# A change to a kernel

A Trainium2 kernel in raw Bass. Each change is traced through the code before it is run; then its result is given, and at the end why.

## The inputs

From the reference program:

~~~python
D_MODEL = 1024
BATCH = 1
SEQ = 1024
DEPTH = 1
GLA_HEADS = 4
GLA_DK = D_MODEL // 2 // GLA_HEADS
GLA_DV = D_MODEL // GLA_HEADS
GLA_GATE_RANK = 16
GLA_TAU = 16.0
GLA_CHUNK = 64
MLA_HEADS = 8
MLA_NOPE = 128
MLA_ROPE = 64
MLA_V = 128
MLA_Q_RANK = 384
MLA_KV_RANK = 256
ROPE_THETA = 10000.0
Q_BLOCK = 128
N_BRANCHES = 2
N_EXPERTS = 16
EC_CAPACITY = 2
EXPERT_FF = 1024
EPS = 1e-6
IN_SPLITS = (
    GLA_HEADS * GLA_DK,
    GLA_HEADS * GLA_DK,
    GLA_HEADS * GLA_DV,
    GLA_HEADS * GLA_DV,
    GLA_GATE_RANK,
    GLA_GATE_RANK,
    MLA_Q_RANK,
    MLA_KV_RANK,
    MLA_ROPE,
    N_BRANCHES * D_MODEL,
)
IN_WIDTH = sum(IN_SPLITS)
kernel_name = "hybrid_gla_mla_expert_choice_block"
_drawn_inputs = setup_inputs
def setup_inputs(seed: int = 0) -> dict:
    key = jax.random.key(seed)
    ks = jax.random.split(key, 24)
    def w(k, shape, fan_in):
        return jax.random.normal(k, shape, jnp.float32) * (fan_in ** -0.5)
    def gain(k, n):
        return 1.0 + 0.02 * jax.random.normal(k, (n,), jnp.float32)
    hq = MLA_NOPE + MLA_ROPE
    return {
        "x": jax.random.normal(ks[0], (BATCH, SEQ, D_MODEL), jnp.float32),
        "positions": jnp.tile(jnp.arange(SEQ, dtype=jnp.int32)[None, :], (BATCH, 1)),
        "g_mix": gain(ks[1], D_MODEL),
        "w_in": w(ks[2], (D_MODEL, IN_WIDTH), D_MODEL),
        "gla_wa2_f": w(ks[3], (GLA_GATE_RANK, GLA_HEADS * GLA_DK), GLA_GATE_RANK),
        "gla_ba_f": 0.1 * jax.random.normal(ks[4], (GLA_HEADS * GLA_DK,), jnp.float32),
        "gla_wa2_b": w(ks[5], (GLA_GATE_RANK, GLA_HEADS * GLA_DK), GLA_GATE_RANK),
        "gla_ba_b": 0.1 * jax.random.normal(ks[6], (GLA_HEADS * GLA_DK,), jnp.float32),
        "gla_onorm": gain(ks[7], GLA_DV),
        "w_gla_out": w(ks[8], (GLA_HEADS * GLA_DV, D_MODEL), GLA_HEADS * GLA_DV),
        "mla_q_norm": gain(ks[9], MLA_Q_RANK),
        "w_uq": w(ks[10], (MLA_Q_RANK, MLA_HEADS * hq), MLA_Q_RANK),
        "mla_kv_norm": gain(ks[11], MLA_KV_RANK),
        "w_ukv": w(ks[12], (MLA_KV_RANK, MLA_HEADS * (MLA_NOPE + MLA_V)), MLA_KV_RANK),
        "q_head_norm": gain(ks[13], hq),
        "k_head_norm": gain(ks[14], hq),
        "w_mla_out": w(ks[15], (MLA_HEADS * MLA_V, D_MODEL), MLA_HEADS * MLA_V),
        "w_o": w(ks[16], (D_MODEL, D_MODEL), D_MODEL),
        "g_ffn": gain(ks[17], D_MODEL),
        "w_router": w(ks[18], (D_MODEL, N_EXPERTS), D_MODEL),
        "w_gate_e": w(ks[19], (N_EXPERTS, D_MODEL, EXPERT_FF), D_MODEL),
        "w_up_e": w(ks[20], (N_EXPERTS, D_MODEL, EXPERT_FF), D_MODEL),
        "w_down_e": w(ks[21], (N_EXPERTS, EXPERT_FF, D_MODEL), EXPERT_FF),
    }
def setup_inputs(seed=0):
    import zlib
    import numpy as np
    out = dict(_drawn_inputs(seed))
    spreads = {}
    factors = {'g_mix': 2.991,
     'gla_ba_f': 3.733,
     'gla_ba_b': 4.099,
     'gla_onorm': 5.076,
     'mla_q_norm': 8.0,
     'mla_kv_norm': 8.0,
     'q_head_norm': 8.0,
     'k_head_norm': 8.0,
     'g_ffn': 3.82}
    for name, (base, spread) in spreads.items():
        noise = np.random.default_rng([zlib.crc32(name.encode()), seed]).standard_normal(out[name].shape)
        drawn = base * np.exp(spread * noise) if base else spread * noise
        out[name] = __import__('jax').numpy.asarray(drawn.astype(out[name].dtype))
    for name, factor in factors.items():
        out[name] = (out[name] * factor).astype(out[name].dtype)
    return out
~~~

## The kernel

This version passes the check below. Parts that the changes do not touch are left out, as marked.

~~~python
import math
from contextlib import ExitStack
import numpy as np
import concourse.bass as bass
from concourse import mybir
P = 128
F32 = mybir.dt.float32
F32R = mybir.dt.float32r
I32 = mybir.dt.int32
U32 = mybir.dt.uint32
ALU = mybir.AluOpType
ACT = mybir.ActivationFunctionType
AX = mybir.AxisListType.X
S = 1024
D = 1024
NT = S // P
KD = D // P
HALF = 512
# ... lines 19 to 23 left out
MH, NOPE, ROPE, MV = 8, 128, 64, 128
HQ = NOPE + ROPE
# ... lines 26 to 48 left out
Q4 = 4
# ... lines 50 to 125 left out
    def wait(self, n=None):
# ... lines 127 to 134 left out
def hybrid_layer(nc, x, positions, g_mix, w_in, gla_wa2_f, gla_ba_f, gla_wa2_b, gla_ba_b, gla_onorm,
# ... lines 136 to 156 left out
    with ExitStack() as ctx:
        def sb_in(stack, name, shape, dt=F32):
            return stack.enter_context(nc.sbuf_tensor(name, shape, dt))
# ... lines 160 to 182 left out
        with mix_mem:
# ... lines 184 to 210 left out
            with early_mem:
                mla_mem = ExitStack()
                with mla_mem:
# ... lines 214 to 216 left out
                        ckvT = sb_in(whole_mem, "ckvT", [P, KVR // P, S])
                    ckvT_hi = sb_in(mla_mem, "ckvT_hi", [P, KVR // P, S], F32R)
                    k_rot = sb_in(mla_mem, "k_rot", [P, NT, ROPE])
                    cos_t = sb_in(mla_mem, "cos_t", [P, NT, RH])
                    sin_t = sb_in(mla_mem, "sin_t", [P, NT, RH])
                    freq = sb_in(mla_mem, "freq", [P, RH])
                    q_cos = sb_in(mla_mem, "q_cos", [P, NT, RH])
                    q_sin = sb_in(mla_mem, "q_sin", [P, NT, RH])
                    w_uq_h = sb_in(mla_mem, "w_uq_h", [P, QR // P, HQ])
                    w_ukv_h = sb_in(mla_mem, "w_ukv_h", [P, KVR // P, NOPE + MV])
                    lat_mem = ExitStack()
                    with lat_mem:
                        w_lat_hi = sb_in(lat_mem, "w_lat_hi", [P, KD, LAT], F32R)
                        w_lat_lo = sb_in(lat_mem, "w_lat_lo", [P, KD, LAT], F32R)
                        hT = sb_in(lat_mem, "hT", [P, KD, S])
                        xs = sb_in(lat_mem, "xs", [P, NT, D])
                        lat_r = xs[:, :, 0:LAT]
                        xT_hi = sb_in(lat_mem, "xT_hi", [P, 2, KD, P], F32R)
                        xT_lo = sb_in(lat_mem, "xT_lo", [P, 2, KD, P], F32R)
                        sq_a = sb_in(lat_mem, "sq_a", [P, D])
                        pos_i = sb_in(lat_mem, "pos_i", [P, NT], I32)
                        pos_f = sb_in(lat_mem, "pos_f", [P, NT])
                        ang = sb_in(lat_mem, "ang", [P, NT, RH])
                        turns_f = sb_in(lat_mem, "turns_f", [P, 2, NT, RH])
                        gate_rows = sb_in(lat_mem, "gate_rows", [P, NT, 2, STACK])
                    head_mem = ExitStack()
                    with head_mem:
                        qR = sb_in(head_mem, "qR", [P, NT, HQ + ROPE])
                        kvR = sb_in(head_mem, "kvR", [P, NT, NOPE + MV])
                        kRr = sb_in(head_mem, "kRr", [P, NT, 2 * ROPE])
                        r_tmp = sb_in(head_mem, "r_tmp", [P, 2, NT // 2, RH])
                        squares = sb_in(head_mem, "squares", [P, 2, HQ])
                        qT_hi = sb_in(head_mem, "qT_hi", [P, S], F32R)
                        qT_lo = sb_in(head_mem, "qT_lo", [P, S], F32R)
                        qr_T = sb_in(head_mem, "qr_T", [P, S], F32R)
                        kT_hi = (d_hi[:, 0, :], sb_in(head_mem, "kT_hi", [P, S], F32R)[:])
                        kT_lo = (d_hi[:, 1, :], sb_in(head_mem, "kT_lo", [P, S], F32R)[:])
                        kr_T = (d_lo[:, 0, :], sb_in(head_mem, "kr_T", [P, S], F32R)[:])
# ... lines 255 to 262 stand in the diff
                        w_kv_hi = sb_in(head_mem, "w_kv_hi", [P, KVR // P, NOPE + MV], F32R)
                        w_kv_lo = sb_in(head_mem, "w_kv_lo", [P, KVR // P, NOPE + MV], F32R)
                        row_max = sb_in(head_mem, "row_max", [P, NT])
                        row_sum = sb_in(head_mem, "row_sum", [P, NT])
                        row_inv = sb_in(head_mem, "row_inv", [P, NT])
            late_mem = ExitStack()
            with late_mem:
                carry = sb_in(late_mem, "carry", [P, KD * S])
                parts_mem = ExitStack()
                with parts_mem:
                    hT_parts = sb_in(parts_mem, "hT_parts", [P, KD, 2, S], F32R)
                last_mem = ExitStack()
                with last_mem:
                    o_sums = sb_in(last_mem, "o_sums", [P, 3, KD // 2, 2, HALF], F32R)
                    pair_raw_mem = ExitStack()
                    with pair_raw_mem:
                        o_raw_odd = sb_in(pair_raw_mem, "o_raw_odd", [P, 2, S])
                    y_hi = sb_in(last_mem, "y_hi", [P, 3, HALF], F32R)
                    third_mem = ExitStack()
                    with third_mem:
                        sb_in(third_mem, "below_o_third", [P, 2, HALF])
                        o_third = sb_in(third_mem, "o_third", [P, HALF])
                    y_lo = sb_in(last_mem, "y_lo", [P, 3, HALF], F32R)
                    y_tmp = sb_in(last_mem, "y_tmp", [P, 2, HALF])
                sb_in(late_mem, "below_gla", [P, KD * 2 * S])
                hT_hi, hT_lo = hT_parts[:, :, 0, :], hT_parts[:, :, 1, :]
                state = carry[:, 0:2 * NSC * DV].rearrange("p (d n v) -> p d n v", d=2, n=NSC)
                hT_again = carry[:, :].rearrange("p (k s) -> p k s", k=KD)
                mT = carry[:, :].rearrange("p (k s) -> p k s", k=KD)
                x1 = carry[:, :].rearrange("p (t d) -> p t d", t=NT)
                mT_hi, mT_lo = hT_hi, hT_lo
                gla_tmp = ExitStack()
                with gla_tmp:
                    out_mem = ExitStack()
                    with out_mem:
                        oaS = sb_in(out_mem, "oaS", [P, 2, S])
                    vr = sb_in(gla_tmp, "vr", [P, NT, 2 * DV])
                    qk_T = sb_in(gla_tmp, "qk_T", [P, 2, S])
                    qt = sb_in(gla_tmp, "qt", [P, 2, S])
# ... lines 302 to 418 left out
        p_tr = sem("p_tr")
        inv_ok = sem("inv_ok")
        inv_out = sem("inv_out")
        inv_in = sem("inv_in")
        pt_hi = sem("pt_hi")
        pt_lo = sem("pt_lo")
        pv_mm = sem("pv_mm")
        ob_ev = sem("ob_ev")
# ... lines 427 to 489 left out
        x1T_hi_ok = Later(pv_mm, 2 * MH)
        x1T_lo_ok = Later(ob_ev, 2 * MH)
# ... lines 492 to 544 left out
            at = (slice(None), j // 5, slice(0, HALF) if j in (0, 5) else slice(HALF, S))
            return d_hi[at], d_lo[at]
        def w_sum(p, n):
            if p < PAIRS:
                return s_raw[:, n, :]
            return stage[:, n // 2, n % 2 * HALF:n % 2 * HALF + HALF]
        def w_whole(p, j):
            if j in SUM_SLOT:
                return w_sum(p, SUM_SLOT[j])
            return d_raw[:, j // 5, 0:HALF] if j == 0 else d_raw[:, j // 5, HALF:S]
        def o_whole(n, k):
            if n == 3:
                return (o_third[:], y_tmp[:, 0, :], y_tmp[:, 1, :], y_c[:])[k]
            return (stage, o_raw_odd)[k % 2][:, n // 2, n % 2 * HALF:n % 2 * HALF + HALF]
        def o_last(k):
            return (stage, o_raw_odd)[k % 2][:, 1, HALF:S]
        def o_split(n, k):
            if n == 3:
                return oT_hi[:, k, HALF:S], oT_lo[:, k, HALF:S]
            return o_sums[:, n, k, 0, :], o_sums[:, n, k, 1, :]
        def o_operand(j, k):
            if j in (0, 1, 4):
                rows, toks = (0 if j == 0 else KD // 2) + k, slice(HALF, S) if j == 4 else slice(0, HALF)
                return oT_hi[:, rows, toks], oT_lo[:, rows, toks]
            return o_split({2: 0, 3: 3, 5: 2, 6: 1}[j], k)
        def t_whole(n, k):
            rows = k if n < 2 else KD // 2 + k
            return hT_again[:, rows, 0:HALF] if n in (0, 2) else hT_again[:, rows, HALF:S]
        def t_split(n, k):
            if n == 3:
                return hT_parts[:, k, 0, HALF:S], hT_parts[:, k, 1, HALF:S]
            return t_parts[:, n, k, 0, :], t_parts[:, n, k, 1, :]
        def h_operand(j, k):
            if j in (0, 1, 4):
                rows, toks = (0 if j == 0 else KD // 2) + k, slice(HALF, S) if j == 4 else slice(0, HALF)
                return hT_parts[:, rows, 0, toks], hT_parts[:, rows, 1, toks]
            return t_split({2: 0, 3: 3, 5: 2, 6: 1}[j], k)
        def probs_part(tile, t, b):
            q = t % NT
# ... lines 584 to 590 stand in the diff
        @block.sync
        def _(sp):
            def load_x(t):
                sp.dma_start(xs[:, t, :], x_rows[t * P:(t + 1) * P, :]).then_inc(tile_io[t], 16)
            load_x(0)
            for j in range(4):
                sp.dma_start(w_lat_raw[:, 2 * j:2 * j + 2, :],
                             w_in_k[:, 2 * j:2 * j + 2, C_LAT:C_LAT + LAT]).then_inc(wlat_in[j], 16)
            for t in range(1, NT):
                load_x(t)
            loads = [(qn_c[:], col(mla_q_norm, QR // P)),
                     (kvn_c[:], col(mla_kv_norm, KVR // P)), (onorm_c[:], col(gla_onorm, DV // P)),
                     (qhn_c[:], col(q_head_norm[0:NOPE], 1)), (khn_c[:], col(k_head_norm[0:NOPE], 1)),
                     (qhr_b[:], spread(q_head_norm[NOPE:HQ], ROPE)), (khr_b[:], spread(k_head_norm[NOPE:HQ], ROPE)),
                     (pos_i[:], positions.rearrange("b (t p) -> p (b t)", p=P)),
                     (w_router_s[:], w_router.rearrange("(k p) e -> p k e", p=P)), (g_ffn_c[:], col(g_ffn, KD))]
            for dst, src in loads:
                sp.dma_start(dst, src, allow_slow_non_contiguous=True).then_inc(small_in, 16)
            assert len(loads) == small_loads
            def load_uq(h):
                if h:
                    sp.wait_ge(prj_mm, group_count(h - 1, 3))
                sp.dma_start(w_uq_h[:], w_uq_k[:, :, h * HQ:(h + 1) * HQ]).then_inc(w_uq_in, 16)
            def load_ukv(h):
                if h > 2:
                    sp.wait_ge(w_kv_parts.sem, w_kv_parts.at(2 * h - 4))
                elif h:
                    sp.wait_ge(prj_mm, group_count(h - 1, 7))
                sp.dma_start(w_ukv_h[:], w_ukv_k[:, :, h * (NOPE + MV):(h + 1) * (NOPE + MV)]).then_inc(w_ukv_in, 16)
            def load_dense(pieces, k, before=0):
                if not isinstance(before, int) or before + k >= 2:
                    sp.wait_ge(d_lo_ok, before + k - 1)
                for dst, src in pieces:
                    sp.dma_start(dst, src).then_inc(d_in[k % 2], 16)
            def load_gla(h, u, before=0):
                slot = d_raw[:, u % 2, :]
                if u < 2:
                    slot = slot.rearrange("p (a c) -> p a c", a=4)
                    load_dense([(slot[:, :, j * DK:(j + 1) * DK], w_in_k[:, 4 * u:4 * u + 4, bass.ds(c + h * DK, DK)])
# ... lines 630 to 636 left out
                slot = d_raw[:, k % 2, :].rearrange("p (a c) -> p a c", a=KD)
                load_dense([(slot[:, i:i + 4, :], w[:, i:i + 4, bass.ds(cb * P, P)]) for i in (0, 4)], k, before)
            def load_out(u):
                n, cols = OUT0 + u, (slice(0, HALF), slice(HALF, D))
                load_dense([(d_raw[:, n % 2, c], w_o_k[:, u % KD, c]) for c in cols], n)
            def load_a2(h):
                for d, w in enumerate((gla_wa2_f, gla_wa2_b)):
                    for row in range(0, STACK, 32):
                        sp.dma_start(w_a2[row:row + RANK, d, :], w[:, bass.ds(h * DK, DK)]).then_inc(wa_in, 16)
                for d, b in enumerate((gla_ba_f, gla_ba_b)):
                    sp.dma_start(b_a2[:, d:d + 1], b[bass.ds(h * DK, DK)].rearrange("(p a) -> p a", a=1),
                                 allow_slow_non_contiguous=True).then_inc(wa_in, 16)
            load_ukv(0)
            load_uq(0)
            sp.wait_ge(consts, 4)
            load_a2(0)
            for j in range(2):
                toks = slice(j * HALF, (j + 1) * HALF)
                sp.wait_ge(hT_ok, 8 * j + 8)
                sp.dma_start(h_dram.rearrange("k p s -> p k s")[:, :, toks], hT[:, :, toks]).then_inc(h_out, 16)
            sp.wait_ge(latT_dve, 5)
            sp.wait_ge(latT_act, 4)
            sp.dma_start(gate_dram, gateT[0:STACK].bitcast(F32)).then_inc(gate_io.sem, 16)
            load_ukv(1)
            load_uq(1)
            def store_ob(h, j):
                cols = slice(j * HALF, (j + 1) * HALF)
                sp.wait_ge(ob_ev, h * 2 + j + 1)
                sp.dma_start(ob_dram[h, :, cols], obS[:]).then_inc(ob_out, 16)
            def store_inverse(h, half):
                m = 2 * h + half
                sp.wait_ge(inv_ok, m + 1)
                if m:
                    sp.wait_ge(inv_in, 16 * m)
                sp.dma_start(inv_dram[half].rearrange("(t p) -> p t", p=P), row_inv[:, Q4 * half:Q4 * half + Q4],
                             allow_slow_non_contiguous=True).then_inc(inv_out, 16)
            def spread_inverse(h, half):
                m = 2 * h + half
                sp.wait_ge(inv_out, 16 * m + 16)
                if m and m < 2 * MH - 1:
                    sp.wait_ge(ob_out, 16 * m)
                sp.dma_start(inverse_at(h, half), spread(inv_dram[half], HALF)).then_inc(inv_in, 16)
            def load_rows(k):
                if k == 0:
                    sp.wait_ge(h_out, 32)
                    sp.wait_ge(seam_tr, MH * 8)
                else:
                    sp.wait_ge(hT_in, 16 * k)
                sp.dma_start(hT_again[:, k, :], h_dram[k]).then_inc(hT_in, 16)
            load_ukv(2)
            for i, n in STEPS:
                if (i, n) == (MH - 2, 0):
                    sp.wait_ge(prj_mm, group_count(MH - 1, 7))
                    sp.wait_ge(gate_io.sem, gate_io.at(16))
                    sp.dma_start(gateT[0:STACK].bitcast(F32), gate_dram).then_inc(gate_io.sem, 16)
                if n == 0 and i:
                    store_inverse(i - 1, 1)
                    if i == MH:
                        spread_inverse(i - 1, 1)
                if n == 2 and i:
                    store_ob(i - 1, 0)
                    if i < MH:
                        spread_inverse(i - 1, 1)
                if n == 4:
                    if i + 2 < MH:
                        load_uq(i + 2)
                    if i + 3 < MH:
                        load_ukv(i + 3)
                    if i < MH:
                        store_inverse(i, 0)
                    if 0 < i < MH:
                        store_ob(i - 1, 1)
                if n == 6:
                    spread_inverse(i, 0)
                if n == 6 and i == MH - 1:
                    load_gla(0, 0)
                    load_gla(0, 1)
                if n % 2 == 0 and 8 * (MH - 1) + 2 <= 8 * i + n:
                    for k in range(2):
                        if 8 * i + n - 8 * (MH - 1) - 2 + k < KD:
                            load_rows(8 * i + n - 8 * (MH - 1) - 2 + k)
            store_ob(MH - 1, 1)
# ... lines 719 to 882 left out
        def _(pool):
# ... lines 884 to 916 left out
            pool.wait_ge(pv_mm, 2 * MH)
# ... lines 918 to 969 left out
        def _(pe):
            def transpose4(bank, rows, srcs):
                for j, src in enumerate(srcs):
                    ins = pe.transpose(ps[0:rows, bank, j * P:(j + 1) * P], src, ident[:])
                return ins
# ... lines 975 to 1030 left out
            def project(h, g):
                bank, count = group_bank(h, g), group_count(h, g)
                if bank == 6 and count > FIRST_GROUPS:
                    if h > 2:
                        pe.wait_ge(ob_ev, 2 * h - 4)
# ... lines 1036 to 1058 left out
            def seam(h, c):
                what, half = divmod(c, 2)
                bank = seam_bank(h, c)
                if bank == 7:
                    last_group = max(FIRST_GROUPS, min(seam_count(h, c) + 5, group_count(MH - 1, 3)))
                    pe.wait_ge(head_sq, 2 * last_group)
                    pe.wait_ge(seam_lo, seam_count(h, c) - 1)
                elif c in (1, 3):
                    pe.wait_ge(seam_lo, seam_count(h, c) - 2)
                if what == 3:
                    pe.wait_ge(k_rot_ok, h + 2)
                else:
                    pe.wait_ge(head_n, 1 + 5 * h if what == 2 else q_count(h, what, half))
                srcs = []
                for j in range(4):
                    t = 4 * half + j
                    srcs.append((qR[:, t, 0:NOPE], qR[:, t, NOPE:NOPE + 2 * ROPE], kvR[:, t, 0:NOPE],
                                 kRr[:, t, :])[what])
                transpose4(bank, P, srcs).then_inc(seam_tr, 1)
            def scores(i, n):
                if n == 0:
                    pe.wait_ge(seam_lo, seam_count(i, 2))
                if n == 4:
                    pe.wait_ge(seam_lo, seam_count(i, 3))
                t = 8 * i + n
                if t >= 2:
                    pe.wait_ge(exp_ok, t - 1)
                for j in range(2):
                    cols = slice(j * HALF, (j + 1) * HALF)
                    bank = ps[:, 2 * (n % 2) + j, :]
                    q = slice(n * P, (n + 1) * P)
                    three(bank, qT_hi[:, q], qT_lo[:, q], kT_hi[i % 2][:, cols], kT_lo[i % 2][:, cols], True, False)
                    pe.matmul(bank, qr_T[:, q], kr_T[i % 2][:, cols], start=False, stop=False)
                    mm = pe.matmul(bank, qr_T[:, q], kr_lo[i % 2][:, cols], start=False, stop=True)
                mm.then_inc(s_mm, 1)
            def probs_T(t):
                pe.wait_ge(exp_ok, t + 1)
                for b in range(2):
                    if t:
# ... lines 1098 to 1104 stand in the diff
                    pe.wait_ge(pt_lo, 2 * (8 * h + 4 * half + 4))
                    pe.wait_ge(v_ok, 2 * h + 2)
                    if h or half:
                        pe.wait_ge(ob_ev, 2 * h + half)
                    if half == 0 and h + 2 < MH:
                        pe.wait_ge(head_sq, 2 * group_count(h + 2, 5))
                for k in ks:
                    mm = three(ps[:, 6, :], v_hi[h % 2][:, k, :], v_lo[h % 2][:, k, :],
                               pT_hi[:, half, k, :], pT_lo[:, half, k, :], k == 0, k == NT - 1)
                if ks[-1] == NT - 1:
                    mm.then_inc(pv_mm, 1)
            def project_qk(h, u, i, first=False):
                if i == 0:
                    pe.wait_ge(d_lo_ok, h * GLA_UNITS + u + 1)
                k = 4 * u + i
                if first:
                    pe.wait_ge(hT_lo_ok, k + 1)
                for j in range(2):
                    if first and k == 0:
                        pe.wait_ge(exp_ok, NT * MH - 1 + j)
                    cols = slice((2 * i + j) * P, (2 * i + j + 1) * P)
                    for half in range(2):
                        toks = slice(half * HALF, (half + 1) * HALF)
                        mm = three(ps[:, 2 * j + half, :], d_hi[:, u, cols], d_lo[:, u, cols],
                                   hT_hi[:, k, toks], hT_lo[:, k, toks], k == 0, k == KD - 1)
                if i == 3:
                    mm.then_inc(d_used, 1)
            for g in FIRST_ORDER[0:4]:
                project(0, g)
            for c in range(7, 14):
                latents_T(c)
            pe.wait_ge(latT_dve, 7)
            pe.wait_ge(latT_act, 7)
            for g in FIRST_ORDER[4:8]:
                project(0, g)
            pe.wait_ge(lat_ev, NT)
            project(1, 4)
            for c in (4, 5, 6, 7):
                seam(0, c)
            for g in range(5, 8):
                project(1, g)
            seam(0, 0)
            project(1, 0)
            seam(0, 2)
            project(1, 1)
            for i, n in STEPS:
                if i < MH:
# ... lines 1152 to 1159 stand in the diff
                    project(*group_at(i, n))
                if i == MH and n < EARLY_ROWS:
                    project_qk(0, 0, n, first=True)
            pe.wait_ge(gate_io.sem, gate_io.at(32))
            def gate_logits(h, d):
                for half in range(2):
                    mm = pe.matmul(ps[:, 6 - 2 * d + half, :], w_a2_split[0:STACK, d, :],
                                   gateT[0:STACK, d, half * HALF:(half + 1) * HALF], start=True, stop=True)
                mm.then_inc(z_mm, 1)
            def vr_product(t, k, slot):
                cols = slice(k % 2 * HALF, (k % 2 + 1) * HALF)
                toks = slice(t * P, (t + 1) * P)
                return three(ps[:, t, :], hT_hi[:, k, toks], hT_lo[:, k, toks],
                             d_hi[:, slot, cols], d_lo[:, slot, cols], k == 0, k == KD - 1)
            def project_vr(h, first):
                pe.wait_ge(d_lo_ok, h * GLA_UNITS + 3)
                for t in (6, 7, 4, 5, 0, 1, 2, 3):
                    if t >= 6 and not first:
                        pe.wait_ge(oa_act, h * 2 + t - 7)
                    if t == 4:
                        pe.wait_ge(z_dve, h * 2 + 2)
                    if t < 4:
                        pe.wait_ge(qk_ev, h * 4 + t + 1)
                    for k in range(2):
                        mm = vr_product(t, k, 0)
                mm.then_inc(d_used, 1)
                for u in range(3, GLA_UNITS):
                    pe.wait_ge(d_lo_ok, h * GLA_UNITS + u + 1)
                    for k in (2 * u - 4, 2 * u - 3):
                        for t in range(NT):
                            mm = vr_product(t, k, u % 2)
                            if k == KD - 1 and t < NT - 1:
                                mm.then_inc(vr_mm, 1)
                    mm.then_inc(d_used, 1)
            def outputs_T(h, half, bank=6):
                pe.wait_ge(o_n, h * 2 + half + 1)
                for j in range(2):
                    transpose4(bank + j, P, [oR[:, 4 * half + t, j * P:(j + 1) * P] for t in range(4)]).then_inc(o_tr, 1)
# ... lines 1198 to 1323 left out
            pe.wait_ge(ob_ev, 2 * MH)
# ... lines 1325 to 1521 left out
        def _(dve):
# ... lines 1523 to 1678 left out
            def q_gain(h, half):
                dve.wait_ge(rstd, HEAD_MEANS + 3 * h + half + 2)
                rows = qR[:, 4 * half:4 * half + 4, 0:HQ]
                gain = stat[:, 4, 4 * half:4 * half + 4].unsqueeze(2).broadcast_to((P, 4, HQ))
                dve.tensor_tensor(rows, rows, gain, ALU.mult).then_inc(head_n, 1)
            def q_rotate(h, half):
                dve.wait_ge(head_n, q_count(h, 0, half))
                at = slice(4 * half, 4 * half + 4)
                x1r, x2r = qR[:, at, NOPE:NOPE + RH], qR[:, at, NOPE + RH:HQ]
                spare1, spare2 = qR[:, at, HQ:HQ + RH], qR[:, at, HQ + RH:HQ + ROPE]
# ... lines 1689 to 1696 left out
                dve.tensor_copy(qR[:, at, HQ:HQ + ROPE], qR[:, at, NOPE:HQ]).then_inc(head_n, 1)
# ... lines 1698 to 1729 left out
            def inverse_sums(h, half):
                m = 2 * h + half
                dve.wait_ge(exp_ok, NT * h + Q4 * half + Q4)
                if m >= 2:
                    dve.wait_ge(inv_out, 16 * (m - 1))
                at = slice(Q4 * half, Q4 * half + Q4)
                dve.reciprocal(row_inv[:, at], row_sum[:, at]).then_inc(inv_ok, 1)
            def probs_low(t):
                for b in range(2):
                    dve.wait_ge(pt_hi, 2 * t + b + 1)
                    low_part(probs_part(pT_lo, t, b), ps[:, 4 + b, :].rearrange("p (k a) -> p k a", k=4),
                             probs_part(pT_hi, t, b)).then_inc(pt_lo, 1)
            def head_out(h, j):
                dve.wait_ge(pv_mm, 2 * h + j + 1)
                if h or j:
                    dve.wait_ge(ob_out, 32 * h + 16 * j)
                dve.wait_ge(inv_in, 32 * h + 16 * j + 16)
                dve.tensor_tensor(obS[:], ps[:, 6, :], inverse_at(h, j), ALU.mult).then_inc(ob_ev, 1)
            def latent_low():
                dve.wait_ge(ckv_parts.sem, ckv_parts.at(1))
                low_part(ckvT_lo[:], ckvT[:], ckvT_lo[:]).then_inc(ckv_parts.sem, 1)
            def w_kv_low(h):
                dve.wait_ge(w_kv_parts.sem, w_kv_parts.at(2 * h - 3))
                low_part(w_kv_lo[:], w_ukv_h[:], w_kv_hi[:]).then_inc(w_kv_parts.sem, 1)
            def rows_low(k):
                dve.wait_ge(hT_hi_ok, k + 1)
                dve.scalar_tensor_tensor(out=hT_lo[:, k, :], in0=hT_again[:, k, :], scalar=g_mix_c[:, k:k + 1],
                                         in1=hT_hi[:, k, :].bitcast(F32), op0=ALU.mult,
                                         op1=ALU.subtract).then_inc(hT_lo_ok, 1)
            dve.wait_ge(lat_sq, NT)
            dve.wait_ge(k_rot_ok, 1)
            k_mean(0)
            v_low(0)
            k_norm(0)
            q_mean(0, 0)
            q_mean(0, 1)
            for c in (4, 5):
                seam_low(0, c)
            q_gain(0, 0)
            q_gain(0, 1)
            for c in (6, 7):
                seam_low(0, c)
            q_rotate(0, 0)
            q_rotate(0, 1)
            seam_low(0, 0)
            w_kv_low(2)
            seam_low(0, 2)
            for i, n in STEPS:
                t = 8 * i + n
                if i < MH:
# ... lines 1780 to 1787 stand in the diff
                    inverse_sums(i, 0)
                if n == 0 and i + 1 < MH:
                    k_mean(i + 1)
                if i == n == 0:
                    latent_low()
                if n == 2 and i and i + 2 < MH:
                    w_kv_low(i + 2)
                if n == 1 and i + 1 < MH:
                    k_norm(i + 1)
                if n == 1 and i:
                    head_out(i - 1, 0)
                if n == 2 and i + 1 < MH:
                    q_mean(i + 1, 0)
                if n == 3 and 0 < i < MH - 1:
                    q_gain(i + 1, 0)
                    q_rotate(i + 1, 0)
                    q_mean(i + 1, 1)
                if n == 4 and i + 1 < MH:
                    v_low(i + 1)
                if n == 4 and i == 0:
                    q_mean(1, 1)
                    q_gain(1, 0)
                if n == 5 and i == 0:
                    q_rotate(1, 0)
                if n == 4 and i:
                    head_out(i - 1, 1)
                if n == 6 and i + 1 < MH:
                    q_gain(i + 1, 1)
                if n == 7 and i + 1 < MH:
                    q_rotate(i + 1, 1)
                if (i, n) in ((MH - 1, 6), (MH, 0)):
                    dense_lo(n // 6 ^ 1)
                    rows_low(n // 6 ^ 1)
                if i == MH and n == 3:
                    rows_low(2)
                    rows_low(3)
            for k in range(4, KD):
                rows_low(k)
            dve.wait_ge(consts, 5)
            dve.wait_ge(ob_out, 32 * MH)
            def gate_weights_low(h):
                dve.wait_ge(wa_hi_ok, h + 1)
                low_part(w_a2_split[64:STACK], w_a2[64:STACK], w_a2_split[64:STACK]).then_inc(wa_lo_ok, 1)
            gate_weights_low(0)
            def first_half_T(h):
                for j in range(2):
                    dve.wait_ge(o_tr, h * 4 + j + 1)
                    dve.tensor_scalar(oaS[:, j, 0:HALF], ps[:, 6 + j, :], onorm_c[:, j:j + 1],
                                      None, ALU.mult).then_inc(oa_dve, 1)
            def gla_head(h, first=False, more=True):
                s = Steps(dve, gla_step, turn=h, per=6)
                mine = h * GLA_UNITS
                def gate_bias(d):
                    dve.wait_ge(z_mm, h * 2 + d + 1)
                    dve.tensor_scalar((zT, zT_back)[d][:].rearrange("p (a c) -> p a c", a=2), ps[:, 6 - 2 * d:8 - 2 * d, :],
                                      b_a2[:, d:d + 1], None, ALU.add).then_inc(z_dve, 1)
                for d in range(2):
                    if d == 0:
                        gate_bias(0)
                        if not first:
                            first_half_T(h - 1)
                        dense_lo(2, mine)
                    dve.wait_ge(z_act, h * 6 + 3 * d + 3)
                    z = (zT, zT_back)[d]
                    dve.scalar_tensor_tensor(out=eT[:], in0=z[:], scalar=0.0, in1=eT[:], op0=ALU.min,
                                             op1=ALU.subtract).then_inc(ls_ok, 1)
                    dve.wait_ge(ls_ok, h * 2 + d + 1)
                    rev = slice(None, None, -1) if d else slice(None)
                    if d == 1:
                        dve.wait_ge(e_ok, h * 6 + 3)
                    s.link(dve.tensor_tensor_scan(bT[:, rev], scan_m[:], eT[:, rev], 0.0, ALU.mult, ALU.add))
                    b4 = bT[:].rearrange("p (n a c) -> p n a c", a=2, c=CH)
                    b3 = bT[:].rearrange("p (n c) -> p n c", c=P)
                    first_half = b4[:, :, d, :]
                    end = slice(0, 1) if d else slice(CH - 1, CH)
                    s.link(dve.tensor_copy(near[:, d, :].unsqueeze(2), first_half[:, :, end]))
                    dve.tensor_tensor(first_half, first_half, near[:, d, :].unsqueeze(2).broadcast_to((P, NSC, CH)),
                                      ALU.subtract).then_inc(b_ok, 1)
# ... lines 1866 to 2363 left out
        def _(act):
# ... lines 2365 to 2445 left out
                lat_squares(t)
            act.wait_ge(lat_mm, NT)
            def take(h, g):
                act.wait_ge(prj_mm, group_count(h, g))
                width = HQ if g < 4 else NOPE + MV
                dst = (qR[:, :, 0:HQ] if g < 4 else kvR)[:, 2 * (g % 4):2 * (g % 4) + 2, :]
                if g in (4, 6) and h:
                    act.wait_ge(v_ok, 2 * h - 1 + g // 6)
                src = ps[:, group_bank(h, g), 0:2 * width].rearrange("p (a c) -> p a c", a=2)
                nc.scalar.activation(dst, src, ACT.Copy)
                stat_at, cols = (4, HQ) if g < 4 else (5, NOPE)
                if g == 0 and h:
                    act.wait_ge(head_n, q_count(h - 1, 0, 1))
                if g == 4 and h:
                    act.wait_ge(head_n, 5 * h - 4)
                if group_count(h, g) > 1:
                    act.wait_ge(head_sq, 2 * group_count(h, g) - 2)
                for j in range(2):
                    t = 2 * (g % 4) + j
                    ins = nc.scalar.activation(squares[:, j, 0:cols], src[:, j, 0:cols], ACT.Square,
                                               accum_out=stat[:, stat_at, t:t + 1])
                    ins.then_inc(head_sq, 1)
            def v_high(h):
                if h >= 2:
                    act.wait_ge(pv_mm, 2 * h - 2)
                act.wait_ge(head_sq, 2 * group_count(h, 7))
                for half in range(2):
                    at = slice(4 * half, 4 * half + 4)
                    nc.scalar.activation(v_hi[h % 2][:, at], kvR[:, at, NOPE:NOPE + MV], ACT.Copy).then_inc(v_hi_ok, 1)
            def seam_high(h, c):
                what, half = divmod(c, 2)
                cols = slice(half * HALF, (half + 1) * HALF)
                act.wait_ge(seam_tr, seam_count(h, c))
                src = ps[:, seam_bank(h, c), :]
                if what % 2 == 0:
                    ins = nc.scalar.activation((qT_hi, kT_hi[h % 2])[what // 2][:, cols], src, ACT.Copy,
                                               scale=(qhn_c, khn_c)[what // 2][:, 0:1])
                else:
# ... lines 2484 to 2491 stand in the diff
                                         ACT.Copy).then_inc(pt_hi, 1)
# ... lines 2493 to 2503 stand in the diff
                act.wait_ge(d_in[n % 2], before * 16 + 32 * (n // 2) + 32)
                if not isinstance(before, int) or before + n >= 2:
                    act.wait_ge(d_used, before + n - 1)
                nc.scalar.activation(d_hi[:, n % 2, :], d_raw[:, n % 2, :], ACT.Copy).then_inc(d_hi_ok, 1)
            def out_hi(u):
                act.wait_ge(d_in[u % 2], 16 * OUT0 + 32 * (u // 2) + 32)
                act.wait_ge(prod_mm.sem, prod_mm.at(PRODUCTS * (PAIRS + Y_PAIRS)))
                nc.scalar.activation(wo_hi[:, u - 2, :], d_raw[:, u % 2, :], ACT.Copy).then_inc(d_hi_ok, 1)
            for g in FIRST_ORDER[0:4]:
                take(0, g)
            for c in range(7, 14, 2):
                latents_T_in(c)
            for g in FIRST_ORDER[4:6]:
                take(0, g)
            v_high(0)
            for g in FIRST_ORDER[6:8]:
                take(0, g)
            act.wait_ge(h_out, 32)
            act.wait_ge(lat_tr, 14)
            for c in (4, 5, 6, 7):
                seam_high(0, c)
            for g in range(4, 8):
                take(1, g)
            def w_kv_high(h):
                act.wait_ge(w_ukv_in, 16 * h + 16)
                nc.scalar.activation(w_kv_hi[:], w_ukv_h[:], ACT.Copy).then_inc(w_kv_parts.sem, 1)
            seam_high(0, 0)
            w_kv_high(2)
            seam_high(0, 2)
            for g in (0, 1):
                take(1, g)
            def rows_high(k):
                act.wait_ge(hT_in, 16 * (k + 1))
                nc.scalar.activation(hT_hi[:, k, :], hT_again[:, k, :], ACT.Copy,
                                     scale=g_mix_c[:, k:k + 1]).then_inc(hT_hi_ok, 1)
            act.wait_ge(gate_io.sem, gate_io.at(16))
            act.wait_ge(latT_dve, 7)
            nc.scalar.activation(ckvT_lo[:], ckvT[:], ACT.Copy).then_inc(ckv_parts.sem, 1)
            for i, n in STEPS:
# ... lines 2543 to 2550 stand in the diff
                    act.wait_ge(prj_mm, group_count(i + 1, 7))
                    w_kv_high(i + 2)
                if (i, n) == (0, 1):
                    act.wait_ge(ckv_parts.sem, ckv_parts.at(2))
                    act.wait_ge(prj_mm, group_count(1, 7))
                    nc.scalar.activation(ckvT_hi[:], ckvT[:], ACT.Copy).then_inc(ckv_parts.sem, 1)
                if n == 4 and i + 1 < MH:
                    v_high(i + 1)
                if i == 0 and n < 2:
                    for g in range(2 * n, 4 * n):
                        take(1, g)
                elif i < MH and group_at(i, n):
                    take(*group_at(i, n))
                if (i, n) in ((MH - 1, 6), (MH, 0)):
                    dense_hi(n // 6 ^ 1)
                    rows_high(n // 6 ^ 1)
            act.wait_ge(s_mm, NT * MH)
            for k in range(EARLY_ROWS, 4):
                rows_high(k)
            act.wait_ge(pv_mm, 2 * MH)
            for k in range(4, KD):
                rows_high(k)
            def gate_weights_high(h):
                act.wait_ge(wa_in, h * 128 + 128)
                if not isinstance(h, int) or h:
                    act.wait_ge(z_mm, h * 2)
                nc.scalar.activation(w_a2_split[0:STACK], w_a2[0:STACK], ACT.Copy).then_inc(wa_hi_ok, 1)
            gate_weights_high(0)
            def second_half_T(h, bank=6):
                for j in range(2):
                    act.wait_ge(o_tr, h * 4 + j + 3)
                    nc.scalar.activation(oaS[:, j, HALF:S], ps[:, bank + j, :], ACT.Copy,
                                         scale=onorm_c[:, j:j + 1]).then_inc(oa_act, 1)
            def gla_head(h, first=False, last=False):
                mine = h * GLA_UNITS
                def take_qk():
                    act.wait_ge(d_used, mine + 2)
                    for c in range(4):
# ... lines 2589 to 2919 left out
~~~

## The check

Each version is built for the chip and then run in the instruction-level simulator with its race detector on. The run must end, and the outputs must be finite and agree with the reference within bounds. A version can fail by a data race, a semaphore race, a deadlock, NaN or inf, wrong values, a read of memory that it has not written, or a refusal by the build. The simulator fills memory that was never written with NaN and refuses most reads of bytes that still belong to an earlier tile.

## Change 1, to the kernel above

~~~diff
--- before.py
+++ after.py
@@ -255,8 +255,7 @@
                         kr_lo = (d_lo[:, 1, :], sb_in(head_mem, "kr_lo", [P, S], F32R)[:])
                         v_hi = (v_hi_even[:], sb_in(head_mem, "v_hi", [P, NT, MV], F32R)[:])
                         v_lo = (v_lo_even[:], sb_in(head_mem, "v_lo", [P, NT, MV], F32R)[:])
-                        probs = sb_in(head_mem, "probs", [P, 2, S])
-                        last_inverse = sb_in(head_mem, "last_inverse", [P, HALF])
+                        probs = sb_in(head_mem, "probs", [P, 3, S])
                         pT_hi = sb_in(head_mem, "pT_hi", [P, 2, NT, HALF], F32R)
                         pT_lo = sb_in(head_mem, "pT_lo", [P, 2, NT, HALF], F32R)
                         obS = sb_in(head_mem, "obS", [P, HALF])
@@ -584,7 +583,7 @@
             return tile[:, q // Q4, 4 * b:4 * b + 4, (q % Q4) * P:(q % Q4 + 1) * P]
         def inverse_at(h, half):
             if (h, half) == (MH - 1, 1):
-                return last_inverse[:]
+                return qR[:].rearrange("p t c -> p (t c)")[:, 0:HALF]
             return obS[:]
         block = ctx.enter_context(nc.Block())
         small_loads = 10
@@ -1098,7 +1097,7 @@
                         pe.wait_ge(pt_lo, 2 * t + b - 1)
                     else:
                         pe.wait_ge(seam_lo, seam_count(0, 1) + b)
-                    transpose4(4 + b, P, [probs[:, t % 2, (4 * b + j) * P:(4 * b + j + 1) * P]
+                    transpose4(4 + b, P, [probs[:, t % 3, (4 * b + j) * P:(4 * b + j + 1) * P]
                                           for j in range(4)]).then_inc(p_tr, 1)
             def values(h, half, ks):
                 if ks[0] == 0:
@@ -1152,8 +1151,8 @@
                     scores(i, n)
                     if seam_at(i, n):
                         seam(*seam_at(i, n))
-                if 0 <= 8 * i + n - 1 < 8 * MH:
-                    probs_T(8 * i + n - 1)
+                if 0 <= 8 * i + n - 2 < 8 * MH:
+                    probs_T(8 * i + n - 2)
                 if pv_at(i, n):
                     values(*pv_at(i, n))
                 if i < MH and group_at(i, n):
@@ -1780,8 +1779,8 @@
                     row_maximum(i, n)
                     if seam_at(i, n):
                         seam_low(*seam_at(i, n))
-                if 0 <= t - 1 < 8 * MH:
-                    probs_low(t - 1)
+                if 0 <= t - 2 < 8 * MH:
+                    probs_low(t - 2)
                 if n == 0 and i:
                     inverse_sums(i - 1, 1)
                 if n == 4 and i < MH:
@@ -2484,8 +2483,6 @@
                     ins = nc.scalar.activation((qr_T, kr_T[h % 2])[what // 2][:, cols], src, ACT.Copy)
                 ins.then_inc(seam_hi, 1)
             def probs_high(t):
-                if t >= 8 and t % Q4 == 0:
-                    act.wait_ge(pv_mm, t // Q4 - 1)
                 for b in range(2):
                     act.wait_ge(p_tr, 2 * t + b + 1)
                     nc.scalar.activation(probs_part(pT_hi, t, b), ps[:, 4 + b, :].rearrange("p (k a) -> p k a", k=4),
@@ -2493,11 +2490,11 @@
             def exponentials(i, n):
                 t = 8 * i + n
                 act.wait_ge(max_ok, t + 1)
-                if t >= 2:
-                    act.wait_ge(p_tr, 2 * (t - 2) + 2)
+                if t >= 3:
+                    act.wait_ge(p_tr, 2 * (t - 3) + 2)
                 if i and n % Q4 == 0:
                     act.wait_ge(inv_ok, 2 * i - 1 + n // Q4)
-                nc.scalar.activation(probs[:, t % 2, :].rearrange("p (a c) -> p a c", a=2),
+                nc.scalar.activation(probs[:, t % 3, :].rearrange("p (a c) -> p a c", a=2),
                                      ps[:, 2 * (n % 2):2 * (n % 2) + 2, :], ACT.Exp, bias=row_max[:, n:n + 1],
                                      accum_out=row_sum[:, n:n + 1]).then_inc(exp_ok, 1)
             def dense_hi(n, before=0):
@@ -2543,8 +2540,8 @@
                 if i < MH and seam_at(i, n):
                     seam_high(*seam_at(i, n))
                 t = 8 * i + n
-                if 0 <= t - 1 < 8 * MH:
-                    probs_high(t - 1)
+                if 0 <= t - 2 < 8 * MH:
+                    probs_high(t - 2)
                 if i < MH:
                     exponentials(i, n)
                 if n == 1 and i and i + 2 < MH:
~~~

### Trace

1. The diff, in order.
 - Allocation: `probs` grows from `[P, 2, S]` to `[P, 3, S]` (8 to 12 KiB). `last_inverse` (2 KiB) goes.
 - `inverse_at(7, 1)` now returns the first 512 columns of `qR`.
 - `probs_T` reads slot `t % 3`.
 - PE and DVE run `probs_T` and `probs_low` for `t - 2` instead of `t - 1`.
 - `probs_high` loses its `pv_mm` wait.
 - `exponentials` writes slot `t % 3` and waits `p_tr` for tile `t - 3`.
 - ACT runs `probs_high(t - 2)`. Banks 4 and 5, `pT_hi` and `pT_lo` are involved.

2. Space: +4 KiB −2 KiB is +2 KiB. The total cannot be formed because lines 160 to 216 are left out. Growth is small.

3. Slots of `probs`. Does `exp(t)` overwrite a tile not yet transposed?
 - Trips 0, 1, 2 use slots 0, 1, 2 with no wait.
 - Trip 3 uses slot 0 and waits `p_tr >= 2`, both transposes of tile 0.
 - Trip 63 uses slot 0 and waits `p_tr >= 122`, tile 60 complete (60 % 3 = 0).
 The slot is held by its own count, so this closes.

4. Does the longer lag deadlock?
 - At step 2, PE issues `scores(0,2)`, which waits `exp_ok >= 1`, then `probs_T(0)`, which waits `exp_ok >= 1`.
 - ACT at step 2 takes `probs_high(0)` before `exp(2)`. Its `p_tr` comes from PE with no need of `exp(2)`.
 - DVE at step 2 does `row_maximum(0,2)`, then `probs_low(0)`, fed by `pt_hi`.
 - `probs_T(1)` at step 3 waits `pt_lo >= 1` and `>= 2`, given by `probs_low(0)` at DVE step 2.
 - The last tile, 63, is handled at step (8,1), in the tail where `STEPS` continues: DVE acts there at (8,3).
 No cycle appears in the printed lines.

5. The removed wait. Tile group m writes half m % 2 of `pT_hi`, last read by `values` of group m − 2. Example: tile 16 (m = 4) needed `pv_mm >= 3`. Now `p_tr` carries the order if `values(1, 0)` is issued on PE before `probs_T(16)` at step (2,2). The Trainium skill's TensorE page says matmuls start and complete in program order. DVE runs `head_out(1, 0)` at (2,1), so `values(1, 0)` is placed around or before that step. `pv_at` itself is left out. This is an open but plausible point.

6. The moved inverse. Is `qR` free from the spread until `head_out(7, 1)`? By its old users, yes. `seam(7, c)` reads reach `scores(7, n)` through `seam_lo`. From there the chain is `s_mm`, `max_ok`, `exp_ok`, `inverse_sums(7,1)`, `inv_ok`, `inv_out`, then `spread_inverse(7,1)` at SP step (8,0). Old readers of `qR` are ordered ahead.

7. Are there other names for those bytes? `late_mem` is entered after `early_mem` exits at the same level, so its tensors start at the base of `early_mem` and alias the MLA buffers. `carry` is 32 KiB at offset 0, `hT_parts` 64 KiB at 32 to 96 KiB, row k at 32 + 8k (hi 4 KiB, lo 4 KiB). Both are already written during the last steps of this phase:
 - `load_rows` DMAs `hT_again[:, k, :]` at (7,2), (7,4), (7,6), (8,0), two rows each.
 - `rows_high(0)` and `rows_low(0)` run at (7,6), row 1 at (8,0).
 - `load_rows(0)` waits `seam_tr, MH * 8`, which declares `qR`-era data dead.

8. Where does `qR` sit? Let X be the bytes of `mla_mem` before the printed `ckvT_hi`. Then come 8 KiB `ckvT_hi`, 2 `k_rot`, 1 + 1 cosines and sines, 0.125 `freq`, 1 + 1 `q_cos`/`q_sin`, 2.25 `w_uq_h`, 2 `w_ukv_h`: 18.375 KiB. The inverse occupies X + 18.375 to X + 20.375.

9. A bound on X. `head_mem` after `qR` starts holds:
 - 8 + 8 + 4 + 1 + 1.5 for `qR` to `squares`, 12 for the q transposes, 16 for the k ones, 8 for v: 58.5
 - 12 `probs`, 64 `pT`, 2 `obS`, 4 `w_kv` parts: 82
 This makes about X + 159 KiB. The SBUF page gives about 208 KiB usable. `d_raw`, `d_hi`, `d_lo` serve the later phases too, so about 24 KiB lies outside. X is therefore at most about 25, and the inverse lies between 18.4 and about 45.5 KiB: in `carry` rows 4 to 7 or in rows 0 and 1 of `hT_parts`.
 The old `last_inverse` sat 66.5 KiB further up, at X + 84.9. That is past the early rows and, for X above about 11, past `hT_parts` entirely.

10. Does each possible place collide?
 - `carry` row 6 or 7: at (8,0) SP issues the spread, then `load_rows(6)`, `load_rows(7)`, waiting only `hT_in`. Neither waits `inv_in`. The DMA page says two DMAs are not ordered by their queue: two unordered writes, with `head_out` reading at (8,4).
 - `carry` row 4 or 5: loaded at (7,6), then the spread overwrites it. `rows_high(4)` waits `hT_in` and `pv_mm`, not `inv_in`, so its read is unordered with the spread.
 - `hT_parts` row 0: written at (7,6). `project_qk(0,0,0,first=True)` on PE reads it at (8,0) with waits on `hT_lo_ok`, `d_lo_ok`, `exp_ok`; none orders it against the spread DMA.
 - Row 1 hi: `rows_high(1)` on ACT at (8,0) waits `hT_in` only, against the spread. Row 1 lo: `rows_low(1)` on DVE has no `inv_in` wait before it either.
 Every place collides. `load_rows` waits on seams, not on the inverse.

11. Access shape: `qR[:].rearrange("p t c -> p (t c)")[:, 0:HALF]` is a contiguous 512-element fp32 view, legal for the DMA and for DVE's second input. The fault is not in legality.

12. Weighing. The slot rotation holds, and the removed `pv_mm` wait is probably carried by PE order. The borrowed `qR` bytes already belong to the next phase's rows, and no semaphore orders the spread against all of their writers and readers. The overlap depends on an unprinted prefix, yet the bound covers all its plausible values. Wrong values would follow, but the race detector should meet the unordered accesses first. A data race is forecast.

Verdict before the run: it fails with a data race (chance of passing: 17 in 100).

### Result

The version failed with a data race.

~~~text
RaceCondition: Single-core race (core 0)
WRITE(qR) without proper synchronization with prior op READ(hT_parts) which is PE instruction #2809, but this WRITE is only synchronized with PE instructions through #2794. The current op is SDMA packets on HWDGE queue of SP (qSPDynamicHW) engines 0,1,2,3,4,5,6,7,8,9,10,11,12,13,14,15 (#105 on engine 0).
Prior Instruction I-4850 :  PE Matmult out=[dt.float32@ps_set+1024:[[4096, 128], [1, 512]]] in=[dt.float32r@hT_parts_set:[[16384, 128], [1, 512]], dt.float32r@d_lo_set+128:[[2048, 128], [1, 128]]] start_tensor_calc=False stop_tensor_calc=False tile_size=(128, 128) tile_position=(0, 0) 
Current Instruction I-260 :  SP DMACopy wait:S[inv_out]>=256 out=[dt.float32@qR_set:[[2048, 128], [1, 512]]] in=[dt.float32@inverse_sums_set+512:[[0, 128], [1, 512]]] queue=qSPDynamicHW mode=Copy oob_is_err=True cce_op=AluOpType.bypass single_packet=False ant_dge_precooked=True  update:S[inv_in]+=16
~~~

## Trying a fix

Step 10, third place: I-260, waiting `inv_out` >= 256, is `spread_inverse(7, 1)` writing `qR`; I-4850, PE #2809, is `project_qk` reading `hT_parts` row 0; the write is ordered only through PE #2794. `probs[:, 2, 0:HALF]` occupies exactly `last_inverse`'s old bytes, beyond those rows.

~~~diff
--- before.py
+++ after.py
@@ -584,5 +584,5 @@
         def inverse_at(h, half):
             if (h, half) == (MH - 1, 1):
-                return qR[:].rearrange("p t c -> p (t c)")[:, 0:HALF]
+                return probs[:, 2, 0:HALF]
             return obS[:]
         block = ctx.enter_context(nc.Block())
~~~

Slot 2 last holds tile 62. At (8,0) DVE runs `probs_low(62)` before `inverse_sums(7, 1)`; its `pt_hi` wait carries `p_tr` >= 126, so the spread follows both transposes. Tile 63 uses slot 0. No allocation or wait is added. The remaining risks are the removed `pv_mm` wait, whose order rests on the unprinted `pv_at`, and later tensors over buffers shifted by 2 KiB. The slot argument outweighs them. Chance of passing: 82 in 100.

The patched version passed the check.

The patched version passes, so slot 2 can take the last inverse with no added wait, and no later fault showed. The patch cures the fault and gives up only the place in `qR`: the three slots, the longer lag, the removed `pv_mm` wait and the removal of `last_inverse` stay, and the allocation stays 2 KiB larger than before the change. That the slot lies beyond `hT_parts` assumes a common base that rests on left-out lines. The pass supports the removed `pv_mm` wait, though `pv_at` is unprinted; the patched version was not run on a chip.

## Why change 1 failed

The rule behind the message is that a write and any other access of the same bytes must be ordered, whatever names the two use. Before the change, `last_inverse` had bytes of its own, 66.5 KiB higher, which no early row of the next phase reused.

A chip would be harmed: `rows_high(0)` precedes the tile-63 exponential in the ACT queue, so the spread overwrites finished `hT_hi` data that later products read (not run).

The trace in hindsight. Steps 7 to 10 decided it and hold; step 10 named the very pair. The counts recheck: 18.375 KiB, 58.5, 82, `p_tr` 122, and rows loaded at (7,2) to (8,0). The bound of about 25 KiB on X in step 9 rested on left-out lines; with the common base it assumed, the message narrows X to roughly 11.6 to 15.6 KiB, hence `hT_parts` row 0, with the end of `carry` row 7 touched as well if X is below about 13.6. Step 5 rested on the left-out `pv_at`; the patched version keeps that wait removed and passes, which settles it for the simulator only. Steps 3 and 4 are likewise supported.

To carry over. When the target of a write moves into an old buffer that looks dead, check which other tensors already reuse those bytes, whether a chain of waits orders the write against their reads and writes, and whether that order leaves their live data intact.
